# A change to a kernel

A Trainium2 kernel in raw Bass. Each change is traced through the code before it is run; then its result is given, and at the end why.

## The inputs

From the reference program:

~~~python
D_MODEL = 1024
BATCH = 1
SEQ = 2048
DEPTH = 1
CHUNK = 64
ROPE_THETA = 10000.0
A_HEADS = 8
A_KV_HEADS = 2
A_HEAD_DIM = 64
A_WINDOW = 128
A_WINDOW_CHUNKS = A_WINDOW // CHUNK
B_HEADS = 4
B_HEAD_DIM = 64
B_V_DIM = 2 * B_HEAD_DIM
Q_BLOCK = 128
N_GROUPS = 4
EXPERTS_PER_GROUP = 8
N_EXPERTS = N_GROUPS * EXPERTS_PER_GROUP
TOP_K = 2
EXPERT_FF = 512
ALPHA = (2.0 * DEPTH) ** 0.25
BETA = (8.0 * DEPTH) ** -0.25
LN_EPS = 1e-5
RMS_EPS = 1e-5
NEG_INF = -1e30
A_Q_W = A_HEADS * A_HEAD_DIM
A_KV_W = A_KV_HEADS * A_HEAD_DIM
B_QK_W = B_HEADS * 2 * B_HEAD_DIM
B_V_W = B_HEADS * B_V_DIM
GATE_W = 2 * D_MODEL
IN_SIZES = [A_Q_W, A_KV_W, A_KV_W, B_QK_W, B_QK_W, B_V_W, GATE_W]
IN_W = sum(IN_SIZES)
IN_SPLITS = [int(v) for v in np.cumsum(IN_SIZES[:-1])]
kernel_name = 'hybrid_swa_sink_diffattn_hmoe_deepnorm'
_drawn_inputs = setup_inputs
def setup_inputs(seed: int = 0) -> dict:
    key = jax.random.key(seed)
    ks = jax.random.split(key, 24)
    L, D = DEPTH, D_MODEL
    f32 = jnp.float32
    nrm = lambda k, shape, std: (jax.random.normal(k, shape, f32) * std)
    x = jax.random.normal(ks[0], (BATCH, SEQ, D), f32)
    offs = jax.random.randint(ks[1], (BATCH, 1), 0, 1024, dtype=jnp.int32)
    positions = (jnp.arange(SEQ, dtype=jnp.int32)[None, :] + offs).astype(jnp.int32)
    return {
        'x': x,
        'positions': positions,
        'w_in': nrm(ks[2], (L, D, IN_W), D ** -0.5),
        'b_gate': nrm(ks[3], (L, GATE_W), 0.02),
        'sinks': nrm(ks[4], (L, A_HEADS), 0.5),
        'lambda_q1': nrm(ks[5], (L, B_HEAD_DIM), 0.1),
        'lambda_k1': nrm(ks[6], (L, B_HEAD_DIM), 0.1),
        'lambda_q2': nrm(ks[7], (L, B_HEAD_DIM), 0.1),
        'lambda_k2': nrm(ks[8], (L, B_HEAD_DIM), 0.1),
        'subln_g': 1.0 + nrm(ks[9], (L, B_V_DIM), 0.02),
        'w_proj_a': nrm(ks[10], (L, A_Q_W, D), BETA * A_Q_W ** -0.5),
        'w_proj_b': nrm(ks[11], (L, B_V_W, D), BETA * B_V_W ** -0.5),
        'w_out': nrm(ks[12], (L, D, D), BETA * D ** -0.5),
        'ln1_g': 1.0 + nrm(ks[13], (L, D), 0.02),
        'ln1_b': nrm(ks[14], (L, D), 0.02),
        'w_group': nrm(ks[15], (L, D, N_GROUPS), D ** -0.5),
        'b_group': nrm(ks[16], (L, N_GROUPS), 0.01),
        'w_router': nrm(ks[17], (L, D, N_EXPERTS), D ** -0.5),
        'b_router': nrm(ks[18], (L, N_EXPERTS), 0.01),
        'w_gate_up': nrm(ks[19], (L, N_EXPERTS, D, 2 * EXPERT_FF), D ** -0.5),
        'w_down': nrm(ks[20], (L, N_EXPERTS, EXPERT_FF, D), BETA * EXPERT_FF ** -0.5),
        'ln2_g': 1.0 + nrm(ks[21], (L, D), 0.02),
        'ln2_b': nrm(ks[22], (L, D), 0.02),
    }
def setup_inputs(seed=0):
    import zlib
    import numpy as np
    out = dict(_drawn_inputs(seed))
    spreads = {}
    factors = {'b_gate': 8.0,
     'sinks': 200.0,
     'lambda_q1': 176.275,
     'lambda_k1': 3.495,
     'lambda_q2': 4.37,
     'lambda_k2': 5.533,
     'subln_g': 20.618,
     'b_group': 22.554,
     'b_router': 15.597,
     'ln2_g': 20.683,
     'ln2_b': 21.381,
     'w_proj_a': 4.61}
    for name, (base, spread) in spreads.items():
        noise = np.random.default_rng([zlib.crc32(name.encode()), seed]).standard_normal(out[name].shape)
        drawn = base * np.exp(spread * noise) if base else spread * noise
        out[name] = __import__('jax').numpy.asarray(drawn.astype(out[name].dtype))
    for name, factor in factors.items():
        out[name] = (out[name] * factor).astype(out[name].dtype)
    return out
~~~

## The kernel

This version passes the check below. Parts that the changes do not touch are left out, as marked.

~~~python
import math
from contextlib import ExitStack
import numpy as np
import concourse.bass as bass
from concourse import mybir
from concourse.alu_op_type import AluOpType as ALU
F32 = mybir.dt.float32
F32R = mybir.dt.float32r
I32 = mybir.dt.int32
ACT = mybir.ActivationFunctionType
AX = mybir.AxisListType
P = 128
SEQ = 2048
D = 1024
KD = D // P
NT = SEQ // P
CHUNK = 64
HD = 64
HALF = HD // 2
A_HEADS = 8
A_KV = 2
B_HEADS = 4
BV = 128
NG = 4
EPG = 8
NE = NG * EPG
FF = 512
# ... lines 28 to 32 left out
A_Q = A_HEADS * HD
A_K = A_KV * HD
B_QK = B_HEADS * 2 * HD
B_V = B_HEADS * BV
QKV = A_Q + 2 * A_K + 2 * B_QK + B_V
GATE = 2 * D
BANK = 512
GROUPS = [(0, 512, 0), (512, 128, 128), (768, 512, 0), (1280, 512, 0), (1792, 0, 512)]
NPIECE = 2 * B_QK // P
MAXT = (2 * SEQ) // P + NE - 1
class Phase:
    def __init__(self, nc, name):
        self.nc, self.name, self.ctx, self.used = nc, name, ExitStack(), []
# ... lines 46 to 54 left out
    def sb(self, name, shape, dt=F32):
        return self.ctx.enter_context(self.nc.sbuf_tensor(f"{self.name}_{name}", shape, dt))
    def ps(self, name, shape, dt=F32):
        return self.ctx.enter_context(self.nc.psum_tensor(f"{self.name}_{name}", shape, dt))
    def sem(self, name):
        self.used.append(self.nc.alloc_semaphore(f"{self.name}_{name}"))
        return self.used[-1]
    def sems(self, name, n):
        return [self.sem(f"{name}{i}") for i in range(n)]
    def block(self):
        return self.ctx.enter_context(self.nc.Block())
RAW = 4
# ... lines 67 to 73 stand in the diff
        self.w_low = ph.sb("w0_low", [P, KD, BANK], F32R)
# ... lines 75 to 81 stand in the diff
def settled(eng, passed):
    eng.sem_inc(passed, 1)
def f(ap):
    return ap.bitcast(F32)
def constants_phase(nc, ident, identr):
    with Phase(nc, "c") as ph:
# ... lines 88 to 90 left out
        def _(pool):
            nc.gpsimd.memset(ident[:], 0.0).then_inc(zeroed, 1)
# ... lines 93 to 96 left out
def project_phase(nc, x_cols, w_in, positions, inv_freq, sinks, w_hi, w_lo, cos_t, sin_t, nsin_t, ident, xt_hi, xt_lo, qk_hi, qk_lo, v_hi, v_lo, oa,
                  lambdas, chunk0):
    QK = 2
    SLOTS = KD // QK
# ... lines 101 to 108 left out
    with Phase(nc, "j") as ph:
# ... lines 110 to 123 left out
        own = ph.sb("own", [P, 2, 2, A_K], F32R)
        back = ph.sb("back", [P, 2, A_K], F32R)
        th = ph.sb("th", [P, BANK], F32R)
        tl = ph.sb("tl", [P, BANK], F32R)
# ... lines 128 to 133 left out
        w_loaded, w_his, w_los = ph.sems("w_loaded", SLOTS), ph.sem("w_his"), ph.sems("w_los", SLOTS)
        tables_in, table_step, angles, tables = ph.sem("tables_in"), ph.sem("table_step"), ph.sem("angles"), ph.sem("tables")
        pg = [ph.ps(f"pg{j}", [P, BANK]) for j in range(3)]
        pt = [ph.ps(f"pt{j}", [P, BANK]) for j in range(2)]
# ... lines 138 to 145 left out
        stored, last_stored = ph.sem("stored"), ph.sem("last_stored")
        k_kept, sink_in, sink_negated, masked = ph.sem("k_kept"), ph.sem("sink_in"), ph.sem("sink_negated"), ph.sem("masked")
        scores, maxed, summed, exped = ph.sem("scores"), ph.sem("maxed"), ph.sem("summed"), ph.sem("exped")
# ... lines 149 to 202 left out
            def load_w(j, q):
                ks_, cs, raw = part_of(j, q)
                if j:
                    sp.wait_ge(w_los[q], j)
                rows = slice(q * QK * P, (q + 1) * QK * P)
                sp.dma_start(raw, w_in[0, rows, cs].rearrange("(k p) n -> p k n", p=P)).then_inc(w_loaded[q], 16)
# ... lines 209 to 430 left out
            def high_w(j):
                for q in range(SLOTS):
                    ks_, cs, raw = part_of(j, q)
                    act.wait_ge(w_loaded[q], 16 * (j + 1))
                    nc.scalar.activation(high_of(j, ks_), raw, ACT.Copy).then_inc(w_his, 1)
# ... lines 436 to 553 left out
        def _(dve):
# ... lines 555 to 560 left out
            def low_w(j):
                for q in range(SLOTS):
                    ks_, cs, raw = part_of(j, q)
                    dve.wait_ge(w_his, SLOTS * j + q + 1)
                    nc.vector.tensor_tensor(low_of(j, ks_), raw, f(high_of(j, ks_)), ALU.subtract).then_inc(w_los[q], 1)
# ... lines 566 to 750 left out
            over_tables(0, 0, STEPS)
            low_x(0, 0)
# ... lines 753 to 759 stand in the diff
    AHEAD = 3
    groups = [(i * P + P + BANK - 1) // BANK for i in range(NQ)]
    before = [sum(groups[:i]) for i in range(NQ + 1)]
    GB = before[NQ]
    SB = MAPS * GB
# ... lines 765 to 796 left out
    def gates_from(first):
# ... lines 798 to 801 left out
        parts = {place: [] for place in places}
        for u in range(NT):
            own = [place for place in places if unit_of[place] == u]
            own = own[:-1] if len(own) > 2 else own
# ... lines 806 to 814 left out
    ended_at = [[[u for u in range(NT) if place_of[h][u, PASSES - 1][0] == n] for n in range(GB)] for h in range(B_HEADS)]
    ended_in = [[[[u for u in range(NT) if place_of[h][u, PASSES - 1] == (n, half)] for half in range(2)] for n in range(GB)]
                for h in range(B_HEADS)]
    split_at = [max(sum(place_of[h][NT - 1, 3 * k + 2]) for h in range(B_HEADS)) + 1 for k in range(KD)]
    for k in range(RAW, KD):
        split_at[k] = max(split_at[k], split_at[k - RAW] + 2)
# ... lines 821 to 829 stand in the diff
        th = ph.sb("th", [P, 2, BANK], F32R)
        tl = ph.sb("tl", [P, 2, BANK], F32R)
        g_raw = chunk0.raw
        g_wh, g_wl = ph.sb("g_wh", [P, KD, BANK], F32R), ph.sb("g_wl", [P, KD, BANK], F32R)
        g_xh, g_xl = chunk0.xh, chunk0.xl
        g_bias = ph.sb("g_bias", [P, 2, BANK])
        g_out = ph.sb("g_out", [P, 2, BANK])
        parts = ph.sb("parts", [P, 2, 2, BV])
        o = ph.sb("o", [P, 2, BV])
        mx = ph.sb("mx", [P, AHEAD + 1, MAPS, 1 + NCH])
        mall = ph.sb("mall", [P, AHEAD + 1, MAPS])
        nb = ph.sb("nb", [P, AHEAD + 1, MAPS])
        sums = ph.sb("sums", [P, AHEAD + 1, MAPS])
        inv = ph.sb("inv", [P, AHEAD + 1, MAPS])
        coef = ph.sb("coef", [P, AHEAD + 1])
        lam_prod = ph.sb("lam_prod", [P, 2, HD])
# ... lines 846 to 849 left out
        pt = [ph.ps(f"t{j}", [P, BANK]) for j in range(2)]
        po = ph.ps("po", [P, 2 * BV])
        pg = ph.ps("pg", [P, BANK])
        g_raw_in, g_x_in, g_bias_in, g_stored = ph.sems("g_raw_in", RAW), ph.sems("g_x_in", 2), ph.sems("g_bias_in", 2), ph.sems("g_stored", 2)
        g_w_hi, g_w_lo, g_product, g_biased, g_done = (ph.sem(n) for n in ("g_w_hi", "g_w_lo", "g_product", "g_biased", "g_done"))
        g_w_used = ph.sem("g_w_used")
        qk_loaded, v_loaded = ph.sems("qk_loaded", NCH), ph.sems("v_loaded", NCH)
        scores, copied, biased, exped = ph.sem("scores"), ph.sem("copied"), ph.sem("biased"), ph.sem("exped")
        combined, turned, t_hi, t_lo = ph.sem("combined"), ph.sem("turned"), ph.sem("t_hi"), ph.sem("t_lo")
        pv, scaled, added, stored = ph.sem("pv"), ph.sem("scaled"), ph.sem("added"), ph.sems("stored", 2)
# ... lines 860 to 863 left out
        def _(sp):
            def part(src, h, piece, c):
# ... lines 866 to 871 left out
            def load_k(h, c):
                if h:
                    sp.wait_ge(scores, SB * (h - 1) + MAPS * (before[NQ - 1] + c) + MAPS)
                for half in range(2):
                    rows = slice(half * HD, (half + 1) * HD)
# ... lines 877 to 884 left out
            def load_w(h, k):
                if KD * h + k >= RAW:
                    sp.wait_ge(g_w_lo, KD * h + k + 1 - RAW)
                at_w = QKV + h * BANK
                sp.dma_start(g_raw[:, k % RAW, :], w_in[0, k * P:(k + 1) * P, at_w:at_w + BANK]).then_inc(g_raw_in[k % RAW], 16)
# ... lines 890 to 908 left out
            for h in range(B_HEADS):
                for n in range(GB):
                    nxt = h + 1
# ... lines 912 to 922 left out
                    if nxt < B_HEADS:
                        if n in (11, 15, 19, 28):
                            load_q(nxt, (11, 15, 19, 28).index(n))
                        if n == 21:
                            load_bias(nxt)
                            for k in range(RAW):
                                load_w(nxt, k)
                        if n in (25, 29, 33):
                            load_k(nxt, (25, 29, 33).index(n))
                        for k in range(RAW, KD):
                            if n == split_at[k - RAW] + 1:
# ... lines 934 to 939 stand in the diff
                        elif nxt < B_HEADS and u + 2 == NT:
                            load_x(nxt, 0)
                if nxt < B_HEADS:
                    for k in range(RAW, KD):
# ... lines 944 to 949 stand in the diff
        def _(pool):
            def hide(k):
                i = k % NQ
                if k > AHEAD:
                    pool.wait_ge(combined, GB * ((k - AHEAD - 1) // NQ) + before[(k - AHEAD - 1) % NQ + 1])
# ... lines 955 to 958 left out
            for h in range(B_HEADS):
                for i in range(NQ):
                    k = NQ * h + i
                    pool.wait_ge(scaled, k + 1)
                    if k >= 2:
                        pool.wait_ge(stored[i % 2], 16 * (k // 2))
# ... lines 965 to 976 left out
        def _(pe):
# ... lines 978 to 1001 left out
            def gate(h, n, half):
                for u, q in gate_at[h].get((n, half), ()):
                    k, part = q // 3, q % 3
# ... lines 1005 to 1056 left out
        def _(act):
# ... lines 1058 to 1067 left out
            def finish(h, i):
# ... lines 1069 to 1073 left out
                nc.scalar.activation(parts[:, i % 2].rearrange("p s d -> p (s d)"), po[:], ACT.Copy, scale=inv[:, i % (AHEAD + 1), 0:1]).then_inc(scaled, 1)
            def high_w(h, k):
                if h and k < KD - 1:
                    act.wait_ge(g_w_used, (KD - 1) * (h - 1) + k + 1)
                elif h:
                    act.wait_ge(g_product, NT * h)
                if KD * h + k < RAW0:
                    act.wait_ge(chunk0.raw_in, 16 * RAW0)
                else:
                    act.wait_ge(g_raw_in[k % RAW], 16 * (KD // RAW * h + k // RAW + (k % RAW >= RAW0)))
                nc.scalar.activation(g_wh[:, k, :], g_raw[:, k % RAW, :], ACT.Copy).then_inc(g_w_hi, 1)
            def gate_out(h, u):
                t = NT * h + u
                act.wait_ge(g_biased, t + 1)
                nc.scalar.activation(g_out[:, u % 2, :], g_out[:, u % 2, :], ACT.Tanh, scale=0.5).then_inc(g_done, 1)
# ... lines 1089 to 1094 stand in the diff
            nc.scalar.activation(lam_exp[:], lam_sum[:], ACT.Exp).then_inc(lam_ready, 1)
            for h in range(B_HEADS):
                for n, (i, g) in enumerate(steps):
# ... lines 1098 to 1102 left out
                    for k in range(KD):
                        if split_at[k] == n and h + 1 < B_HEADS:
                            high_w(h + 1, k)
                        elif (split_at[k] - GB if h else first_split[k]) == n:
                            high_w(h, k)
                    for more, j, m in exps_in(h, n):
                        if h + more < B_HEADS:
                            exps(h + more, j, m)
                    for u in ended_at[h][n - 1] if n else ():
# ... lines 1112 to 1117 stand in the diff
            for u in range(2):
                act.wait_ge(g_stored[u], 16 * (NT // 2 * B_HEADS - u))
        @block.vector
        def _(dve):
            dve.wait_ge(none_seen, 1)
            def lambda_sums():
                dve.wait_ge(chunk0.lam_in, 64)
                nc.vector.tensor_tensor(lam_prod[:], chunk0.lam[:, 0:4:2, :], chunk0.lam[:, 1:4:2, :], ALU.mult).then_inc(lam_step, 1)
                dve.wait_ge(lam_step, 1)
                nc.vector.reduce_sum(lam_sum[:], lam_prod[:], axis=AX.X).then_inc(lam_step, 1)
            def lambda_of_sums():
                dve.wait_ge(lam_ready, 1)
                nc.vector.tensor_tensor(neg_lam[:], lam_exp[:, 1:2], lam_exp[:, 0:1], ALU.subtract).then_inc(lam_step, 1)
# ... lines 1131 to 1133 left out
            def copies(h, i, g):
                u, ks = i % (AHEAD + 1), keys(i, g)
                for m in range(MAPS):
                    n = SB * h + MAPS * (before[i] + g) + m
                    dve.wait_ge(scores, n + 1)
                    own = ks.stop == (i + 1) * P
                    end = ks.stop - CHUNK if own else ks.stop
# ... lines 1141 to 1172 left out
            def low(h, i, g):
# ... lines 1174 to 1177 left out
                nc.vector.tensor_tensor(tl[:, n % 2, 0:ks.stop - ks.start], pt[n % 2][:, 0:ks.stop - ks.start],
                                        f(th[:, n % 2, 0:ks.stop - ks.start]), ALU.subtract).then_inc(t_lo, 1)
            def low_w(h, k):
                dve.wait_ge(g_w_hi, KD * h + k + 1)
                nc.vector.tensor_tensor(g_wl[:, k, :], g_raw[:, k % RAW, :], f(g_wh[:, k, :]), ALU.subtract).then_inc(g_w_lo, 1)
            def gate_bias(h, u):
                t = NT * h + u
                if u == 0:
                    dve.wait_ge(g_bias_in[h % 2], 16 * (h // 2 + 1))
                dve.wait_ge(g_product, t + 1)
# ... lines 1188 to 1193 stand in the diff
                maximum(0, i)
                bias(0, i)
# ... lines 1196 to 1202 left out
            for h in range(B_HEADS):
                for n, (i, g) in enumerate(steps):
# ... lines 1205 to 1227 left out
                    for block_of in made:
                        copies(*block_of)
# ... lines 1230 to 1250 stand in the diff
        y = ph.sb("y", [P, 2, D])
        gam = ph.sb("gam", [P, D])
        bet = ph.sb("bet", [P, D])
        sg = ph.sb("sg", [P, BV])
# ... lines 1255 to 1259 left out
        wr_hl = ph.sb("wr_hl", [P, KD, 2 * NL], F32R)
        br, fold = ph.sb("br", [P, NL]), ph.sb("fold", [2 * NL, NL])
        pt = ph.ps("pt", [P, D])
# ... lines 1263 to 1266 left out
        oin_in, gt_in, xin_in = ph.sems("oin_in", 2), ph.sems("gt_in", 2), ph.sems("xin_in", 2)
        squared, rooted, normed, rms_step, norm_step = (ph.sem(n) for n in ("squared", "rooted", "normed", "rms_step", "norm_step"))
        ab_turned, ab_hi, ab_lo = ph.sem("ab_turned"), ph.sem("ab_hi"), ph.sem("ab_lo")
# ... lines 1270 to 1273 left out
        out_step, stored = ph.sem("out_step"), ph.sems("stored", 2)
        last_affine = ph.sem("last_affine")
        wr_in, wr_split, fold_step = ph.sem("wr_in"), ph.sem("wr_split"), ph.sem("fold_step")
        raw_in, w_his, w_los = ph.sems("raw_in", 8), ph.sem("w_his"), ph.sem("w_los")
        ph.used.append(tail)
        warmed = ph.sem("warmed")
        landed, r_turned, r_hi, r_lo = ph.sems("landed", 6), ph.sem("r_turned"), ph.sem("r_hi"), ph.sem("r_lo")
        r_product, lt_done, folded, logits = ph.sem("r_product"), ph.sem("lt_done"), ph.sem("folded"), ph.sem("logits")
# ... lines 1282 to 1294 stand in the diff
            return not isinstance(t, int) or 0 <= t < NT
        def over_steps(eng, step):
# ... lines 1297 to 1306 left out
        def _(sp):
            def load_o(t, u):
                sp.dma_start(oin[:, u, 0:A_Q], oa[bass.ts(t, P), :]).then_inc(oin_in[u], 16)
                sp.dma_start(oin[:, u, A_Q:], ob[bass.ts(t, P), :]).then_inc(oin_in[u], 16)
            def load_g(t, u):
                sp.dma_start(gt[:, u, :], gates[bass.ts(t, P), :]).then_inc(gt_in[u], 16)
            def load_x(t, u):
                sp.dma_start(xin[:, u, :], x[0, bass.ts(t, P), :]).then_inc(xin_in[u], 16)
            def step(t, k, u):
                if is_tile(t + 2):
                    sp.wait_ge(ab_turned, t + 1)
                    load_o(t + 2, u)
                if is_tile(t - 1) and is_tile(t + 1):
                    sp.wait_ge(gated_b, t)
                    load_g(t + 1, 1 - u)
                if is_tile(t - 2) and is_tile(t):
                    sp.wait_ge(y_done, t - 1)
# ... lines 1324 to 1346 stand in the diff
                sp.dma_start(wr[:, :, NG:], w_router[0].rearrange("(k p) n -> p k n", p=P)).then_inc(wr_in, 16)
            sp.dma_start(br[:, 0:NG], b_group.to_broadcast([P, NG])).then_inc(wr_in, 16)
            sp.dma_start(br[:, NG:], b_router.to_broadcast([P, NE])).then_inc(wr_in, 16)
            step(1, 0, 1)
            load_x(1, 1)
            for src, dst in ((ln_g, gam), (ln_b, bet)):
# ... lines 1353 to 1363 left out
            def store(t):
# ... lines 1365 to 1369 left out
                sp.dma_start(acc[bass.ts(t, P), :], y[:, t % 2, :]).then_inc(stored[t % 2], 16)
# ... lines 1371 to 1376 left out
            for u in range(2):
                sp.wait_ge(stored[u], 32 * (NT // 2 + 1))
        @block.tensor
        def _(pe):
            def turn(src, done, ks=range(KD)):
                for k in ks:
                    last = nc.tensor.transpose(pt[:, k * P:(k + 1) * P], src[:, k * P:(k + 1) * P], ident[:])
# ... lines 1384 to 1396 stand in the diff
            def turn_row(r):
                buf = turned_in[r % 3]
# ... lines 1399 to 1409 left out
                elif r > 2:
                    pe.wait_ge(r_lo, r - 2)
# ... lines 1412 to 1414 left out
            def logits_of(i):
                w = i % 2
                pe.wait_ge(r_lo, B * i + B)
# ... lines 1418 to 1420 left out
                else:
# ... lines 1422 to 1431 stand in the diff
            def folds(i):
# ... lines 1433 to 1440 left out
            def step(t, k, u):
                first = isinstance(t, int) and t == 0
# ... lines 1443 to 1497 left out
        def _(act):
            for u in range(2):
                act.sem_inc(stored[u], 32)
            def root(t):
                act.wait_ge(squared, t + 1)
# ... lines 1503 to 1512 stand in the diff
                    nc.scalar.activation(mh[:], pt[:], ACT.Copy).then_inc(m_hi, 1)
                if is_tile(t + 1):
                    root(t + 1)
                if isinstance(t, int) and t == 0:
                    for n in range(KA + KB, KA + KB + 4):
                        high_w(n)
# ... lines 1519 to 1526 left out
                if is_tile(t - 2) and not (isinstance(t, int) and t >= NT):
                    act.wait_ge(affine, t - 1)
                    act.dma_start(x1[bass.ts(t - 2, P), :], y[:, u, :]).then_inc(stored[u], 16)
                    act.dma_start(acc[bass.ts(t - 2, P), :], y[:, u, :]).then_inc(stored[u], 16)
                if isinstance(t, int) and t == 1:
                    act.wait_ge(wr_in, 64)
                    nc.scalar.activation(wr_hl[:, :, 0:NL], wr, ACT.Copy).then_inc(wr_split, 1)
                if isinstance(t, int) and t == NT:
                    for r in range(5):
                        high_row(r)
# ... lines 1537 to 1543 stand in the diff
            act.wait_ge(vec_step, 2)
            nc.scalar.activation(sd[:], eps[:], ACT.Sqrt).then_inc(warmed, 1)
# ... lines 1546 to 1558 stand in the diff
            copy_logits(0)
            for i in range(1, NBATCH):
                for r in range(B * i + 2, min(B * i + 6, NT)):
                    high_row(r)
                copy_logits(i)
            for u in range(2):
                act.wait_ge(stored[u], 32 * (NT // 2 + 1))
        @block.gpsimd
        def _(pool):
# ... lines 1568 to 1570 left out
            for half in range(2):
                pool.wait_ge(fold_step, half + 1)
                nc.gpsimd.affine_select(out=fold[:], in_=fold[:], compare_op=ALU.not_equal, fill=1.0, base=-half * NL,
                                        pattern=[[-1, NL]], channel_multiplier=1).then_inc(fold_step, 1)
# ... lines 1575 to 1585 left out
        @block.vector
        def _(dve):
# ... lines 1588 to 1595 stand in the diff
                dve.wait_ge(oin_in[u], 32 * (k + 1))
                nc.vector.tensor_tensor(pb[:, 0:B_V], b, b, ALU.mult).then_inc(rms_step, 1)
                dve.wait_ge(rms_step, 3 * t + 1)
                nc.vector.reduce_sum(ss[:], heads(pb[:, 0:B_V]), axis=AX.X).then_inc(squared, 1)
# ... lines 1600 to 1610 stand in the diff
                nc.vector.tensor_tensor(heads(b), heads(b), ri[:].unsqueeze(2).to_broadcast([P, B_HEADS, BV]), ALU.mult).then_inc(rms_step, 1)
                dve.wait_ge(rms_step, 3 * t + 3)
# ... lines 1613 to 1619 stand in the diff
                dve.wait_ge(stored[u], 32 * (k + 1))
# ... lines 1621 to 1632 left out
                if isinstance(t, int) and t == NT - 1:
                    dve.wait_ge(vec_in, 32)
                    nc.vector.scalar_tensor_tensor(y[:, u, :], y[:, u, :], mv[:, 0:1], gam[:], ALU.subtract, ALU.mult).then_inc(centred, 1)
                    dve.wait_ge(centred, NT)
                    nc.vector.scalar_tensor_tensor(y[:, u, :], y[:, u, :], rs[:], bet[:], ALU.mult, ALU.add).then_inc(last_affine, 1)
                else:
                    nc.vector.tensor_scalar(y[:, u, :], y[:, u, :], mv[:, 0:1], rs[:], ALU.subtract, ALU.mult).then_inc(centred, 1)
# ... lines 1640 to 1647 stand in the diff
            def step(t, k, u):
                if is_tile(t - 1):
                    dve.wait_ge(m_hi, t)
                    nc.vector.tensor_tensor(ml[:], pt[:], f(mh[:]), ALU.subtract).then_inc(m_lo, 1)
# ... lines 1652 to 1666 left out
                if isinstance(t, int) and t == 0:
                    for n in range(KA + KB + 4, len(w_slices)):
                        low_w(n)
                if isinstance(t, int) and t == 1:
                    dve.wait_ge(wr_split, 1)
                    nc.vector.tensor_tensor(wr_hl[:, :, NL:], wr, f(wr_hl[:, :, 0:NL]), ALU.subtract).then_inc(wr_split, 1)
                if isinstance(t, int) and t == NT:
# ... lines 1674 to 1684 stand in the diff
                low_row(r)
            for i in range(1, NBATCH):
                for r in range(B * i + 2, min(B * i + 6, NT)):
# ... lines 1688 to 1690 left out
def route_phase(nc, lg, bounds, idx, weight, x1_pad, raw, load_raw):
    SLOTS = MAXT + 1
    with Phase(nc, "r") as ph:
        values = ph.sb("values", [P, 2, NT, 3, SLOTS], F32R)
        rows = ph.sb("rows", [P, 2, NT, P], F32R)
# ... lines 1696 to 1712 left out
        both, upto = ph.sb("both", [P, NE, NT], F32R), ph.sb("upto", [P, NE, NT], F32R)
        same = ph.sb("same", [P, NE, NT])
        place = ph.sb("place", [P, NT, NE])
        cnt, cnt_f, tiles, first, ones32 = ph.sb("cnt", [P, NE], I32), *(ph.sb(n, [P, NE]) for n in ("cnt_f", "tiles", "first", "ones32"))
# ... lines 1717 to 1870 left out
def expert_phase(nc, ident, x1, idx, weight, bounds, raw, load_raw, acc, ln_g, ln_b, out):
    EARLY = 4
# ... lines 1873 to 1877 left out
    HP = FF // PIECES
    HX = D // 2
# ... lines 1880 to 1893 left out
        py, px = ph.ps("py", [P, D]), ph.ps("px", [P, D])
# ... lines 1895 to 1897 left out
        w_hi, w_lo = ph.sem("w_hi"), ph.sem("w_lo")
# ... lines 1899 to 2194 left out
def program(nc, a, out, phases=99):
    def dram(name, shape):
        return nc.dram_tensor(name, shape, F32, kind="Internal").ap()
    xt_hi, xt_lo = dram("xt_hi", (NT, P, D)), dram("xt_lo", (NT, P, D))
    qk_hi, qk_lo = dram("qk_hi", (NPIECE, P, SEQ)), dram("qk_lo", (NPIECE, P, SEQ))
    v_hi, v_lo = dram("v_hi", (NT, P, B_V)), dram("v_lo", (NT, P, B_V))
    gates = dram("gates", (SEQ, GATE))
    with ExitStack() as ctx:
        ident = ctx.enter_context(nc.sbuf_tensor("ident", [P, P], F32))
        constants_phase(nc, ident, None)
# ... lines 2205 to 2224 stand in the diff
        def load_raw(sp, raw, e, s):
            src, k = (a["w_gate_up"], s) if s < KD else (a["w_down"], s - KD)
            return sp.dma_start(raw[:, s, :], src[0, bass.ds(e, 1), k * P:(k + 1) * P, :].rearrange("a p n -> p (a n)"))
        with Phase(nc, "rw") as ph:
            raw = ph.sb("raw", [P, KD + FF // P, D])
            route_phase(nc, lg, bounds, idx, weight, x1[SEQ:, :], raw, load_raw)
# ... lines 2231 to 2252 left out
~~~

## The check

Each version is built for the chip and then run in the instruction-level simulator with its race detector on. The run must end, and the outputs must be finite and agree with the reference within bounds. A version can fail by a data race, a semaphore race, a deadlock, NaN or inf, wrong values, a read of memory that it has not written, or a refusal by the build. The simulator fills memory that was never written with NaN and refuses most reads of bytes that still belong to an earlier tile. The race detector takes semaphore waits and drains, with what follows from them, as order. Queue order serves between TensorE's matmuls and transposes, except in the row-tile case below; on another engine it does not order a compute instruction's write after an earlier compute instruction's read, whatever the distance. It also counts as data races, when nothing orders them, two engines on one PSUM bank and 32-partition quadrant, reads included; two matmuls from different row tiles of one tiling mode into one bank and quadrant; and two Pool instructions in which different Q7 cores both read or both write the same 16 partitions, the cores being counted from each operand's start partition. A wait on an engine's compute instruction covers its earlier compute instructions. Most reads of SBUF or PSUM bytes last written under another tensor's name are refused, padding included.

## Change 1, to the kernel above

~~~diff
--- before.py
+++ after.py
@@ -67,7 +67,7 @@
 RAW0 = 2
 O_STORES = 16 * 4
 class Chunk0:
-    def __init__(self, ph):
+    def __init__(self, ph, lam):
         self.w = ph.sb("w0", [P, KD, BANK], F32R)
         self.q, self.kh, self.kl = (self.w[:, n:n + 2, :] for n in (0, 2, 4))
         self.v = self.w[:, 6:8, :].rearrange("p a (b s n) -> p (a b) s n", s=2, n=BV)
@@ -75,7 +75,7 @@
         self.xh, self.xl = (self.w_low[:, n:n + 4, :].rearrange("p (u a) n -> p u (a n)", u=2) for n in (0, 4))
         self.rows = ph.sb("rows", [P, 2, D])
         self.raw = self.rows[:].rearrange("p u (a n) -> p (u a) n", n=BANK)
-        self.lam = ph.sb("lam_in", [P, 4, HD])
+        self.lam = lam
         self.qk_in, self.v_in, self.lam_in = ph.sem("qk_in"), ph.sem("v_in"), ph.sem("lam_in")
         self.x_in, self.raw_in = ph.sem("x_in"), ph.sem("raw_in")
         self.o_left = ph.sem("o_left")
@@ -753,7 +753,8 @@
             low_w(0)
             low_w(1)
             over_tiles(dve, tile)
-def diff_attention_phase(nc, w_in, b_gate, xt_hi, xt_lo, gates, ident, qk_hi, qk_lo, v_hi, v_lo, ob, chunk0, tail):
+LEAD = A_Q // P
+def diff_attention_phase(nc, w_in, b_gate, xt_hi, xt_lo, gates, ident, qk_hi, qk_lo, v_hi, v_lo, oa, ob, chunk0, lead, lead_w, tail):
     MAPS = 2
     NQ = SEQ // P
     NCH = SEQ // BANK
@@ -821,9 +822,10 @@
     first_split = [0, 0, 1, 1, 1, 1, 2, 2]
     assert split_at == sorted(split_at) and max(split_at) <= GB + 1
     with Phase(nc, "b") as ph:
-        qs = [chunk0.q] + [ph.sb(f"q{c}", [P, MAPS, BANK], F32R) for c in range(1, NCH)]
-        kh = [chunk0.kh] + [ph.sb(f"kh{c}", [P, MAPS, BANK], F32R) for c in range(1, NCH)]
-        kl = [chunk0.kl] + [ph.sb(f"kl{c}", [P, MAPS, BANK], F32R) for c in range(1, NCH)]
+        chunk_at = [lead[:, n, :].rearrange("p (m n) -> p m n", m=MAPS) for n in range(3 * (NCH - 1))]
+        qs, kh, kl = ([own] + chunk_at[n * (NCH - 1):(n + 1) * (NCH - 1)] for n, own in enumerate((chunk0.q, chunk0.kh, chunk0.kl)))
+        LEAD_LOAD, LEAD_SPLIT = {before[NQ - 3]: (0, 1), before[NQ - 3] + 4: (2, 3)}, {before[NQ - 3] + n: s for s, n in enumerate((2, 3, 6, 7))}
+        lead_in, lead_hi, lead_lo, lead_o = ph.sems("lead_in", 2), ph.sem("lead_hi"), ph.sem("lead_lo"), ph.sem("lead_o")
         vhl = [chunk0.v] + [ph.sb(f"v{c}", [P, BANK // P, 2, BV], F32R) for c in range(1, NCH)]
         sc = [ph.sb(f"sc{u}", [P, MAPS, (NQ - AHEAD + u) * P]) for u in range(AHEAD + 1)]
         at = ph.sb("at", [P, 2, BANK])
@@ -934,6 +936,17 @@
                                 load_w(nxt, k)
                         if n in (37, 39):
                             load_v(nxt, (37, 39).index(n))
+                    if nxt == B_HEADS:
+                        for s in LEAD_LOAD.get(n, ()):
+                            sp.wait_ge(g_w_lo, KD * B_HEADS)
+                            if s >= 2:
+                                sp.wait_ge(lead_lo, s - 1)
+                            sp.dma_start(chunk0.rows[:, s % 2, :], lead_w[0, s * P:(s + 1) * P, :]).then_inc(lead_in[s % 2], 16)
+                        if n == GB - 2:
+                            sp.wait_ge(lead_lo, LEAD - 1)
+                            sp.wait_ge(stored[0], 16 * (NQ // 2 * (B_HEADS - 1) + 1))
+                            sp.dma_start(chunk0.rows[:, 0, 0:A_Q], oa[0:P, :]).then_inc(lead_o, 16)
+                            sp.dma_start(chunk0.rows[:, 0, A_Q:], ob[0:P, :]).then_inc(lead_o, 16)
                     for u in ended_at[h][n]:
                         if u + 2 < NT:
                             load_x(h, u + 2)
@@ -944,6 +957,7 @@
                         if split_at[k - RAW] + 1 >= GB:
                             load_w(nxt, k)
                     load_x(nxt, 1)
+            sp.wait_ge(lead_o, 32)
             sp.wait_ge(added, NQ * B_HEADS)
             sp.dma_start(ob[SEQ - P:, B_V - BV:], o[:, (NQ - 1) % 2, :]).then_inc(tail, 16)
         @block.gpsimd
@@ -1089,6 +1103,10 @@
                 act.wait_ge(g_done, t + 1)
                 act.dma_start(gates[u * P:(u + 1) * P, h * BANK:(h + 1) * BANK], g_out[:, u % 2, :]).then_inc(
                     tail if t == NT * B_HEADS - 1 else g_stored[u % 2], 16)
+            def high_lead(s):
+                act.wait_ge(lead_in[s % 2], 16 * (s // 2 + 1))
+                act.wait_ge(scores, SB * B_HEADS)
+                nc.scalar.activation(lead[:, s, :], chunk0.rows[:, s % 2, :], ACT.Copy).then_inc(lead_hi, 1)
             for m in range(MAPS):
                 exps(0, 0, m)
             act.wait_ge(lam_step, 2)
@@ -1112,6 +1130,8 @@
                         gate_out(h, u)
                     for u in ended_at[h - 1][GB - 1] if n == 0 and h else ():
                         gate_out(h - 1, u)
+                    if h == B_HEADS - 1 and n in LEAD_SPLIT:
+                        high_lead(LEAD_SPLIT[n])
             finish(B_HEADS - 1, NQ - 1)
             for u in ended_at[B_HEADS - 1][GB - 1]:
                 gate_out(B_HEADS - 1, u)
@@ -1188,6 +1208,9 @@
                 if t >= 2:
                     dve.wait_ge(g_stored[u % 2], 16 * (t // 2))
                 nc.vector.tensor_tensor(g_out[:, u % 2, :], pg[:], g_bias[:, h % 2, :], ALU.add).then_inc(g_biased, 1)
+            def low_lead(s):
+                dve.wait_ge(lead_hi, s + 1)
+                nc.vector.tensor_tensor(lead[:, LEAD + s, :], chunk0.rows[:, s % 2, :], f(lead[:, s, :]), ALU.subtract).then_inc(lead_lo, 1)
             for i in range(AHEAD):
                 for g in range(groups[i]):
                     copies(0, i, g)
@@ -1230,21 +1253,25 @@
                     ready = [(hh, j) for hh, j, c in made if c == groups[j] - 1]
                     for u in ended_in[h][n][0]:
                         gate_bias(h, u)
+                    if h == B_HEADS - 1 and n in LEAD_SPLIT:
+                        low_lead(LEAD_SPLIT[n])
             for u in ended_in[B_HEADS - 1][GB - 1][1]:
                 gate_bias(B_HEADS - 1, u)
-def merge_phase(nc, ident, tail, w_slices, oa, ob, gates, x, subln_g, ln_g, ln_b, x1, acc, w_group, b_group, w_router, b_router, lg):
+def merge_phase(nc, ident, chunk0, lead, tail, w_slices, oa, ob, gates, x, subln_g, ln_g, ln_b, x1, acc, w_group, b_group, w_router, b_router, lg):
     KA, KB = A_Q // P, B_V // P
     NL = NG + NE
     B = BANK // P
     NBATCH = NT // B
     FROM_DRAM = NT - 2
     with Phase(nc, "m") as ph:
-        w_hi = ph.sb("w_hi", [P, len(w_slices), D], F32R)
-        w_lo = ph.sb("w_lo", [P, len(w_slices), D], F32R)
+        out_hi, out_lo = ph.sb("w_hi", [P, KD, D], F32R), ph.sb("w_lo", [P, KD, D], F32R)
+        kept_hi, kept_lo = (w[:].rearrange("p a b -> p (a b)").rearrange("p (k n) -> p k n", n=D) for w in (chunk0.w, chunk0.w_low))
+        w_hi = [lead[:, n, :] for n in range(LEAD)] + [kept_hi[:, n, :] for n in range(KB)] + [out_hi[:, n, :] for n in range(KD)]
+        w_lo = [lead[:, LEAD + n, :] for n in range(LEAD)] + [kept_lo[:, n, :] for n in range(KB)] + [out_lo[:, n, :] for n in range(KD)]
         gt = ph.sb("gt", [P, 2, GATE])
         xin = ph.sb("xin", [P, 2, D])
-        oin = ph.sb("oin", [P, 2, A_Q + B_V])
-        abh, abl = ph.sb("abh", [P, D], F32R), ph.sb("abl", [P, D], F32R)
+        oin = chunk0.rows
+        abh, abl = lead[:, 2 * LEAD, :], ph.sb("abl", [P, D], F32R)
         mh, ml = ph.sb("mh", [P, D], F32R), ph.sb("ml", [P, D], F32R)
         pa = ph.sb("pa", [P, D])
         pb = ph.sb("pb", [P, D])
@@ -1282,13 +1309,15 @@
         block = ph.block()
         raw = [xin[:, 0, :], xin[:, 1, :], y[:, 0, :], y[:, 1, :], gam[:], bet[:], gt[:, 1, 0:D], gt[:, 1, D:]]
         RS = len(raw) - 2
-        slot_of = [n if n < len(raw) else (n - len(raw)) % RS for n in range(len(w_slices))]
-        use_of = [slot_of[:n].count(slot_of[n]) for n in range(len(w_slices))]
-        user_before = [max((m for m in range(n) if slot_of[m] == slot_of[n]), default=-1) for n in range(len(w_slices))]
+        later = range(LEAD, len(w_slices))
+        slot_of = {n: n - LEAD if n - LEAD < len(raw) else (n - LEAD - len(raw)) % RS for n in later}
+        use_of = {n: sum(slot_of[m] == slot_of[n] for m in later if m < n) for n in later}
+        user_before = {n: max((m for m in later if m < n and slot_of[m] == slot_of[n]), default=None) for n in later}
         wr = y[:, 1, 0:KD * NL].rearrange("p (k n) -> p k n", n=NL)
         land = [oin[:, 0, :], oin[:, 1, :], gt[:, 0, 0:D], gt[:, 0, D:], gt[:, 1, 0:D], gt[:, 1, D:]]
         turned_in = [psa, psb, pt]
-        th, tl = (w[:, 0:2 * B, :].rearrange("p k n -> p (k n)").rearrange("p (a c n) -> p a c n", a=2, c=KD) for w in (w_hi, w_lo))
+        th, tl = ([part.rearrange("p k n -> p (k n)").rearrange("p (c n) -> p c n", c=KD) for part in parts]
+                  for parts in ((lead[:, 0:LEAD, :], kept_hi), (lead[:, LEAD:2 * LEAD, :], kept_lo)))
         lt = pa[0:2 * NL, :].rearrange("p (a n) -> p a n", a=2)
         plt, pl = psw[0:2 * NL, 0:BANK], psw[:, BANK:BANK + B * NL].rearrange("p (v n) -> p v n", v=B)
         def is_tile(t):
@@ -1324,23 +1353,24 @@
                     load_x(t, u)
             def load_w(n):
                 w, k = w_slices[n]
-                if user_before[n] >= 0:
-                    sp.wait_ge(w_los, user_before[n] + 1)
+                if user_before[n] is not None:
+                    sp.wait_ge(w_los, user_before[n] - LEAD + 1)
                 sp.dma_start(raw[slot_of[n]], w[0, k * P:(k + 1) * P, :]).then_inc(raw_in[slot_of[n]], 16)
-            load_o(0, 0)
-            load_w(0)
+            sp.sem_inc(oin_in[0], 32)
+            load_w(LEAD)
             sp.dma_start(sg[:], subln_g.to_broadcast([P, BV])).then_inc(sg_in, 16)
             sp.wait_ge(tail, 32)
-            for n in range(1, KA + KB):
+            load_w(LEAD + 1)
+            load_g(0, 0)
+            for n in range(LEAD + 2, KA + KB):
                 load_w(n)
             load_o(1, 1)
-            load_g(0, 0)
             for n in range(KA + KB, len(w_slices)):
                 load_w(n)
             sp.wait_ge(w_los, len(raw))
             load_g(1, 1)
             step(0, 0, 0)
-            sp.wait_ge(w_los, len(w_slices))
+            sp.wait_ge(w_los, len(later))
             load_x(0, 0)
             with nc.allow_non_contiguous_dma("short rows of the router's weights"):
                 sp.dma_start(wr[:, :, 0:NG], w_group[0].rearrange("(k p) n -> p k n", p=P)).then_inc(wr_in, 16)
@@ -1384,13 +1414,13 @@
                 last.then_inc(done, 1)
             def part(out, hi, lo, ks, w0, first, end, split=False):
                 for k in ks:
-                    if split:
-                        pe.wait_ge(w_los, w0 + k + 1)
+                    if split and w0 + k >= LEAD:
+                        pe.wait_ge(w_los, w0 + k - LEAD + 1)
                     for j in range(D // BANK):
                         js, at, kw = slice(j * BANK, (j + 1) * BANK), slice(k * P, (k + 1) * P), w0 + k
-                        nc.tensor.matmul(out[:, js], hi[:, at], w_hi[:, kw, js], start=(k == first), stop=False)
-                        nc.tensor.matmul(out[:, js], lo[:, at], w_hi[:, kw, js], start=False, stop=False)
-                        last = nc.tensor.matmul(out[:, js], hi[:, at], w_lo[:, kw, js], start=False, stop=(k == end))
+                        nc.tensor.matmul(out[:, js], hi[:, at], w_hi[kw][:, js], start=(k == first), stop=False)
+                        nc.tensor.matmul(out[:, js], lo[:, at], w_hi[kw][:, js], start=False, stop=False)
+                        last = nc.tensor.matmul(out[:, js], hi[:, at], w_lo[kw][:, js], start=False, stop=(k == end))
                 return last
             def product(out, hi, lo, ks, w0, done, split=False):
                 part(out, hi, lo, ks, w0, ks[0], ks[-1], split).then_inc(done, 1)
@@ -1422,10 +1452,10 @@
                     pe.wait_ge(lt_done, i)
                 for c in range(KD):
                     def high():
-                        return nc.tensor.matmul(plt, wr_hl[:, c, :], th[:, w, c, :], start=(c == 0), stop=(c == KD - 1))
+                        return nc.tensor.matmul(plt, wr_hl[:, c, :], th[w][:, c, :], start=(c == 0), stop=(c == KD - 1))
                     if c == 0:
                         high()
-                    nc.tensor.matmul(plt[0:NL, :], wr_hl[:, c, 0:NL], tl[:, w, c, :], start=False, stop=False)
+                    nc.tensor.matmul(plt[0:NL, :], wr_hl[:, c, 0:NL], tl[w][:, c, :], start=False, stop=False)
                     if c:
                         last = high()
                 last.then_inc(r_product, 1)
@@ -1503,10 +1533,10 @@
                 nc.scalar.activation(rt[:], ss[:], ACT.Sqrt, bias=eps[:], scale=1.0 / BV).then_inc(rooted, 1)
             def high_w(n):
                 act.wait_ge(raw_in[slot_of[n]], 16 * (use_of[n] + 1))
-                nc.scalar.activation(w_hi[:, n, :], raw[slot_of[n]], ACT.Copy).then_inc(w_his, 1)
+                nc.scalar.activation(w_hi[n], raw[slot_of[n]], ACT.Copy).then_inc(w_his, 1)
             def high_ab(t):
                 act.wait_ge(ab_turned, t + 1)
-                nc.scalar.activation(abh[:], pt[:], ACT.Copy).then_inc(ab_hi, 1)
+                nc.scalar.activation(abh, pt[:], ACT.Copy).then_inc(ab_hi, 1)
             def step(t, k, u):
                 if is_tile(t - 1):
                     act.wait_ge(m_turned, t)
@@ -1537,7 +1567,7 @@
             def high_row(r):
                 act.wait_ge(r_turned, r + 1)
                 i, at = r // B, slice(r % B * P, (r % B + 1) * P)
-                nc.scalar.activation(th[:, i % 2, :, at], turned_in[r % 3][:].rearrange("p (c n) -> p c n", c=KD), ACT.Copy).then_inc(r_hi, 1)
+                nc.scalar.activation(th[i % 2][:, :, at], turned_in[r % 3][:].rearrange("p (c n) -> p c n", c=KD), ACT.Copy).then_inc(r_hi, 1)
             def copy_logits(i):
                 act.wait_ge(r_product, i + 1)
                 nc.scalar.activation(lt[:, i % 2, :], plt, ACT.Copy).then_inc(lt_done, 1)
@@ -1546,13 +1576,11 @@
             act.wait_ge(warmed, 1)
             act.wait_ge(first_turned, 1)
             nc.scalar.activation(abh[:, 0:A_Q], pt[:, 0:A_Q], ACT.Copy).then_inc(first_hi, 1)
-            high_w(0)
             root(0)
-            for n in range(1, KA):
-                high_w(n)
+            high_w(KA)
             act.wait_ge(ab_turned, 1)
             nc.scalar.activation(abh[:, A_Q:], pt[:, A_Q:], ACT.Copy).then_inc(ab_hi, 1)
-            for n in range(KA, KA + KB):
+            for n in range(KA + 1, KA + KB):
                 high_w(n)
             over_steps(act, step)
             high_row(5)
@@ -1588,8 +1616,8 @@
             def heads(ap):
                 return ap.rearrange("p (h d) -> p h d", h=B_HEADS)
             def low_w(n):
-                dve.wait_ge(w_his, n + 1)
-                nc.vector.tensor_tensor(w_lo[:, n, :], raw[slot_of[n]], f(w_hi[:, n, :]), ALU.subtract).then_inc(w_los, 1)
+                dve.wait_ge(w_his, n - LEAD + 1)
+                nc.vector.tensor_tensor(w_lo[n], raw[slot_of[n]], f(w_hi[n]), ALU.subtract).then_inc(w_los, 1)
             def rms(t, k, u):
                 b = oin[:, u, A_Q:]
                 first = isinstance(t, int) and t == 0
@@ -1600,11 +1628,9 @@
                 if first:
                     dve.wait_ge(first_hi, 1)
                     nc.vector.tensor_tensor(abl[:, 0:A_Q], pt[:, 0:A_Q], f(abh[:, 0:A_Q]), ALU.subtract).then_inc(first_lo, 1)
-                    low_w(0)
                     dve.wait_ge(sg_in, 16)
                     nc.vector.tensor_scalar(sg[:], sg[:], 1.0 - LAM_INIT, None, ALU.mult).then_inc(sg_scaled, 1)
                     dve.wait_ge(sg_scaled, 1)
-                    low_w(1)
                 dve.wait_ge(rooted, t + 1)
                 nc.vector.reciprocal(ri[:], rt[:]).then_inc(rms_step, 1)
                 dve.wait_ge(rms_step, 3 * t + 2)
@@ -1613,7 +1639,7 @@
                 nc.vector.tensor_tensor(heads(b), heads(b), sg[:].unsqueeze(1).to_broadcast([P, B_HEADS, BV]), ALU.mult).then_inc(normed, 1)
             def low_ab(t):
                 dve.wait_ge(ab_hi, t + 1)
-                nc.vector.tensor_tensor(abl[:], pt[:], f(abh[:]), ALU.subtract).then_inc(ab_lo, 1)
+                nc.vector.tensor_tensor(abl[:], pt[:], f(abh), ALU.subtract).then_inc(ab_lo, 1)
             def norm(t, k, u):
                 dve.wait_ge(w_done, t + 1)
                 dve.wait_ge(xin_in[u], 16 * (k + 1))
@@ -1640,8 +1666,8 @@
             def low_row(r):
                 dve.wait_ge(r_hi, r + 1)
                 i, at = r // B, slice(r % B * P, (r % B + 1) * P)
-                nc.vector.tensor_tensor(tl[:, i % 2, :, at], turned_in[r % 3][:].rearrange("p (c n) -> p c n", c=KD),
-                                        f(th[:, i % 2, :, at]), ALU.subtract).then_inc(r_lo, 1)
+                nc.vector.tensor_tensor(tl[i % 2][:, :, at], turned_in[r % 3][:].rearrange("p (c n) -> p c n", c=KD),
+                                        f(th[i % 2][:, :, at]), ALU.subtract).then_inc(r_lo, 1)
             def read_logits(i):
                 dve.wait_ge(folded, i + 1)
                 nc.vector.tensor_tensor(lg[:, B * i:B * (i + 1), :], pl, br[:].unsqueeze(1).to_broadcast([P, B, NL]), ALU.add).then_inc(logits, 1)
@@ -1674,11 +1700,10 @@
                     for r in range(3):
                         low_row(r)
             rms(0, 0, 0)
-            for n in range(2, KA):
-                low_w(n)
+            low_w(KA)
             dve.wait_ge(ab_hi, 1)
             nc.vector.tensor_tensor(abl[:, A_Q:], pt[:, A_Q:], f(abh[:, A_Q:]), ALU.subtract).then_inc(ab_lo, 1)
-            for n in range(KA, KA + KB):
+            for n in range(KA + 1, KA + KB):
                 low_w(n)
             over_steps(dve, step)
             for r in range(B, B + 2):
@@ -2205,20 +2230,21 @@
         lambdas = [a["lambda_q1"], a["lambda_k1"], a["lambda_q2"], a["lambda_k2"]]
         oa, ob = dram("oa", (SEQ, A_Q)), dram("ob", (SEQ, B_V))
         tail = nc.alloc_semaphore("tail")
+        lg = ctx.enter_context(nc.sbuf_tensor("lg", [P, NT, NG + NE], F32))
         with Phase(nc, "jb") as both:
-            chunk0 = Chunk0(both)
+            chunk0 = Chunk0(both, lg[:].rearrange("p t n -> p (t n)")[:, 0:4 * HD].rearrange("p (n d) -> p n d", d=HD))
             with Phase(nc, "qkv") as ph:
                 w_hi = ph.sb("w_hi", [P, KD, QKV - BANK], F32R)
                 w_lo = ph.sb("w_lo", [P, KD, QKV - BANK], F32R)
                 cos_t, sin_t, nsin_t = (ph.sb(n, [P, NT, HALF]) for n in ("cos", "sin", "nsin"))
                 project_phase(nc, a["x_cols"], a["w_in"], a["positions"], a["inv_freq"], a["sinks"], w_hi, w_lo, cos_t, sin_t, nsin_t, ident, xt_hi, xt_lo, qk_hi, qk_lo, v_hi, v_lo, oa,
                               lambdas, chunk0)
-            diff_attention_phase(nc, a["w_in"], a["b_gate"], xt_hi, xt_lo, gates, ident, qk_hi, qk_lo, v_hi, v_lo, ob, chunk0, tail)
-        x1, acc = dram("x1", (SEQ + P, D)), dram("acc", (SEQ + P, D))
-        lg = ctx.enter_context(nc.sbuf_tensor("lg", [P, NT, NG + NE], F32))
-        w_slices = [(a[w], k) for w in ("w_proj_a", "w_proj_b", "w_out") for k in range(a[w].shape[1] // P)]
-        merge_phase(nc, ident, tail, w_slices, oa, ob, gates, a["x"], a["subln_g"], a["ln1_g"], a["ln1_b"], x1, acc,
-                    a["w_group"], a["b_group"], a["w_router"], a["b_router"], lg)
+            lead = both.sb("lead", [P, 2 * LEAD + 1, D], F32R)
+            diff_attention_phase(nc, a["w_in"], a["b_gate"], xt_hi, xt_lo, gates, ident, qk_hi, qk_lo, v_hi, v_lo, oa, ob, chunk0, lead, a["w_proj_a"], tail)
+            x1, acc = dram("x1", (SEQ + P, D)), dram("acc", (SEQ + P, D))
+            w_slices = [(a[w], k) for w in ("w_proj_a", "w_proj_b", "w_out") for k in range(a[w].shape[1] // P)]
+            merge_phase(nc, ident, chunk0, lead, tail, w_slices, oa, ob, gates, a["x"], a["subln_g"], a["ln1_g"], a["ln1_b"], x1, acc,
+                        a["w_group"], a["b_group"], a["w_router"], a["b_router"], lg)
         bounds = ctx.enter_context(nc.sbuf_tensor("bounds", [P, NE + 1], I32))
         idx = ctx.enter_context(nc.sbuf_tensor("idx", [P, MAXT + 1], I32))
         weight = ctx.enter_context(nc.sbuf_tensor("weight", [P, MAXT + 1], F32))
~~~

### Trace

1. The diff, in order.
- `Chunk0` takes `lam` from outside.
- The b phase gains `lead`, `lead_w` and `oa`. Chunks 1..3 of q, kh and kl become views of `lead`. New semaphores: `lead_in` ×2, `lead_hi`, `lead_lo`, `lead_o`.
- SP loads w_proj_a slices 0..3 into `chunk0.rows`, then tile 0 of oa/ob. ScalarE gets `high_lead`, VectorE gets `low_lead`.
- Merge: w_hi/w_lo become lists over `lead`, `chunk0.w`, `chunk0.w_low` and two smaller tensors. `oin` becomes `chunk0.rows`, `abh` becomes `lead[:, 8, :]`. Slot tables start at LEAD. `load_o(0, 0)` becomes `sp.sem_inc(oin_in[0], 32)`. th/tl become lists.
- Program: `lg` is allocated before "jb", and merge runs inside "jb", so chunk0 and lead stay allocated.

2. Shapes. LEAD = 512/128 = 4, NCH = 4, so `lead` has 9 rows of 1024: q1..q3 at 0..2, kh1..kh3 at 3..5, kl1..kl3 at 6..8. Each splits as (2, 512). `lg` has 16*36 = 576 floats and lam needs 256. chunk0.w is 8*512 = 4096 floats, giving four rows of 1024 = KB. `lead[:, 0:4, :]` flattens to 4096 = 8*512 for th. `chunk0.rows` is [P, 2, 1024], equal to A_Q + B_V. All shapes agree.

3. Does `high_lead` overwrite q/k chunks still in use? groups are 1×4, 2×4, 3×4, 4×4, so GB = 40 and before[13] = 28. LEAD_LOAD = {28: (0,1), 32: (2,3)}; LEAD_SPLIT = {30:0, 31:1, 34:2, 35:3}. `act.wait_ge(scores, SB * B_HEADS)` requires every score matmul. `low_lead` waits lead_hi and inherits that order. Could that wait stick? Scores run AHEAD = 3 blocks ahead, so at block 13 no later block remains. The existing `load_q(nxt, 3)` at n = 28 fits this. The PE's own lines are left out.

4. Rows reuse. The loads wait `g_w_lo >= 32`, the last low_w of head 3, so g_raw is idle. s=2 waits lead_lo ≥ 1 and s=3 waits ≥ 2, which free rows 0 and 1. high_lead(2) waits lead_in[0] ≥ 32, and load 2 was issued only after load 0 had been consumed. SP at n=32 needs VectorE's n=31. Its x tiles were requested when tile u-2 ended, so SP has already issued them. No cycle appears.

5. Tile 0 of ob. SP waits lead_lo ≥ 3 and stored[0] ≥ 16*(8*3+1) = 400. Block 0 of head 3 is k=48, the 25th even store. Pool waits for the previous store of that parity before the next block, so 400 is reached only with that store landed. oa[0:P] comes from the j phase. Its store's wait is left out. SP waits lead_o ≥ 32 before leaving, so `sem_inc(oin_in[0], 32)` announces landed data.

6. Slot tables. Slices 4..11 take slots 0..7, slices 12..15 slots 0..3. load_w(12) waits w_los ≥ 4-4+1 = 1, load_w(15) waits 4. low_w(n) waits w_his ≥ n-3. `w_los >= len(raw)` = 8 covers slices 10 and 11 in gt[:, 1] before load_g(1, 1). len(later) = 12 guards load_x and wr. PE needs no w_los for slices 0..3, which are finished in b. Counts hold.

7. What is still in flight when merge starts? The b phase ends with `sp.dma_start(ob[SEQ - P:, B_V - BV:], o[:, (NQ - 1) % 2, :]).then_inc(tail, 16)` and the last gates store from g_out[:, 1], also on `tail`. The only printed wait is SP's `sp.wait_ge(tail, 32)` in merge. So bytes of o[:, 1] and g_out[:, 1] must stay untouched until then. The layout moved, so the addresses need working out.

8. Let X be the end of `lead`. Both phases allocate from X now. Phase b, in bytes from X:
- v1..v3: 12288.
- sc: 13312+14336+15360+16384 = 59392, to 71680.
- at 75776, th 79872, tl 83968, g_wh 100352, g_wl 116736, g_bias 120832.
- g_out 120832..124928, parts to 126976, o 126976..128000.
So o[:, 1] is 127488..128000 and g_out[:, 1] is 122880..124928.

9. Merge from X:
- w_hi 32768, w_lo 65536, gt 81920, xin 90112, abl 94208, mh 98304, ml 102400, pa 106496, pb 110592.
- y 118784, gam 122880, bet 126976, sg 126976..127488.
- Then the left-out lines 1255 to 1259, from 127488 on.
g_out[:, 1] lies under bet, first written by load_w(9), after the tail wait: safe. xin[:, 0], written before it, lies at 81920..86016 over tl and g_wh, both finished. sg lies on o[:, 0], whose store uses stored[0]. Its final wait is not printed.

10. The tensors from 127488 lie exactly on o[:, 1]. Which are they? `ss`, `rt`, `ri`, `mv`, `rs`, `eps`, `sd` are used in merge and declared in no printed line. They belong in the gap before `wr_hl`. They are a few [P, 4], [P, 2] and [P, 1] tensors, so they plausibly fit wholly in those 512 bytes. The exact order is unseen.

11. When are they first written? `rms(0, 0, 0)` waits only `oin_in[u] >= 32`, now met by SP's sem_inc ahead of `sp.wait_ge(tail, 32)`. It writes pb, then `reduce_sum(ss[:], ...)`. root(0) writes rt after `squared`, and sd is written after vec_step. None of these waits reaches `tail`. The Trainium skill's DMA bandwidth and descriptors page makes the completion semaphore the only assurance that a DMA is done, so a phase boundary on the engines does not end the DMA's read of o[:, 1].

12. Was this overlap in the old layout? Old b began its v chunks at 512+41984+36864 = 79360, so o[:, 1] was at 206848..207360. Old merge started at 2816: w_hi/w_lo to 133888, gt 150272, xin 158464, oin 166656, abh/abl 174848, mh/ml 183040, pa/pb 191232, y 199424, gam 203520, bet 207616, sg to 208128. There o[:, 1] lay under bet, loaded after the tail wait, with the small tensors beyond it. Now X = 512+2304+40960+36864 = 80640, so o[:, 1] is at 208128..208640 and the small tensors begin at 208128. The overlap is new.

13. Remaining places. Space in b grows by 1280 bytes, to 208640 plus small tensors, under about 208 KiB if those stay small. `abh` as an AP bitcasts and slices legally. The kept tensors are read under their own names.

14. Weighing. The handover of lead and rows is closed by scores, lead_lo, stored[0] and lead_o. The tail store's source is not: merge's first small statistics are written over o[:, 1] with no order against the DMA reading it. The expected failure is a data race, subject to the left-out declarations and allocator padding. Otherwise the version would pass.

Verdict before the run: it fails with a data race (chance of passing: 27 in 100).

### Result

The version read memory that it had not written, or went out of bounds.

~~~text
RuntimeError: Attempt to read data for sbuf tensor b_o (id: 55) accessed memory that's potentially conflicting with
  - m_eps (line 56, 
~~~

## Trying a fix

Steps 8 to 11 found this: `b_o` (id 55) still feeds the tail store when `m_eps`, likely in the gap of step 10, is written over `o[:, 1]`. The message is cut after "line 56,". `o` must lie under a tensor first loaded after the `tail` wait; `gam` is one.

~~~diff
--- before.py
+++ after.py
@@ -836,7 +836,7 @@
         g_xh, g_xl = chunk0.xh, chunk0.xl
         g_bias = ph.sb("g_bias", [P, 2, BANK])
+        o = ph.sb("o", [P, 2, BV])
         g_out = ph.sb("g_out", [P, 2, BANK])
         parts = ph.sb("parts", [P, 2, 2, BV])
-        o = ph.sb("o", [P, 2, BV])
         mx = ph.sb("mx", [P, AHEAD + 1, MAPS, 1 + NCH])
         mall = ph.sb("mall", [P, AHEAD + 1, MAPS])
~~~

From X, `o` becomes 120832..121856, under `gam`; `g_out[:, 1]` becomes 123904..125952, under `bet`. Both are first loaded after `sp.wait_ge(tail, 32)`. `parts` ends at 128000, beneath `bet`, `sg` and the small tensors, but Pool's last addition has finished by `added`. The space total is unchanged. The left-out declarations and a second fault hidden by the early stop remain risks; passing is more likely than not. Chance of passing: 80 in 100.

The patched version passed the check.

The pass bears out the placement; the patched version was not run on a chip. It cures the fault by placement, adds no wait, and gives up no part of the change. "`o` must lie under a tensor" is too strong: a wait on `tail` before `b` ends would also serve. That "Pool's last addition has finished by `added`" guesses at left-out lines.

## Why change 1 failed

The rule that decides the case is in the check's text: most reads of SBUF or PSUM bytes last written under another tensor's name are refused. Merge's small tensor was written first, and the store's read came after it. The lines that declare and write `eps` are left out; the message gives its name, and step 9 puts merge's small tensors from 127488 on, which within `o` leaves only `o[:, 1]`. Before the change `o[:, 1]` lay under `bet`, whose first load follows `sp.wait_ge(tail, 32)`.

A chip would be exposed too: the Trainium skill's DMA page makes only the full completion semaphore proof that a DMA is done, so the store could send statistics or the bytes of `eps` to `ob`. That was not run.

The trace in hindsight. Steps 7 to 12 reached the right bytes and the missing order. Step 14 went wrong: "The expected failure is a data race". It did not ask which complaint the simulator raises when the new owner writes before the old tensor's read. The small tensors belong to merge, so a refusal under the tensor's name should have been weighed above the race.

Step 11 followed the first writes of `ss`, `rt` and `sd` but not that of `eps`, which step 10 had listed among the tensors there. Its writer is not printed.

Step 9 left `sg` over `o[:, 0]` unresolved, although `sg` is loaded before the tail wait and the printed lines show no final wait on that store. In the patched version this overlap is gone: all of `o` lies under `gam`, and `sg` lies over `parts`.

To carry over. When a change moves allocations and a DMA store is left in flight across a phase boundary, compute which new tensor lands on its source and whether its first write follows the store's wait. If in the run that write comes before the store's read and the new tensor has another name, expect this checker to refuse the late read.
